# A change to a kernel

A Trainium2 kernel in Tile. Each change is traced through the code before it is run; then its result is given, and at the end why.

## The inputs

From the reference program:

~~~python
D_MODEL = 1024
BATCH = 1
SEQ = 256
DEPTH = 2
FOX_HEADS = 8
FOX_HEAD_DIM = 64
FOX_WIDTH = FOX_HEADS * FOX_HEAD_DIM
MLA_HEADS = 8
MLA_NOPE_DIM = 64
MLA_ROPE_DIM = 32
MLA_V_DIM = 64
MLA_WIDTH = MLA_HEADS * MLA_V_DIM
D_MIX = FOX_WIDTH + MLA_WIDTH
Q_LORA_RANK = 256
KV_LORA_RANK = 128
ROPE_THETA = 10000.0
IN_WIDTH = 3 * FOX_WIDTH + FOX_HEADS + Q_LORA_RANK + KV_LORA_RANK + MLA_ROPE_DIM
Q_BLOCK = 128
N_GROUPS = 8
EXPERTS_PER_GROUP = 4
N_EXPERTS = N_GROUPS * EXPERTS_PER_GROUP
TOP_K_IN_GROUP = 2
D_EXPERT = 256
EXPERT_BLOCK = 128
NORM_EPS = 1e-6
CONV_CH = D_MODEL // 2
CONV_WIDTH = 31
DIFF_QK_DIM = 64
DIFF_V_DIM = 2 * DIFF_QK_DIM
DIFF_HEADS = D_MODEL // 256
MOBA_HEAD_DIM = 64
MOBA_HEADS = D_MODEL // 128
MOBA_BLOCK = 256
MOBA_TOPK = 3
MOBA_Q_CHUNK = 32
ATTN_Q_BLOCK = 128
D_FF = 4 * D_MODEL
N_BRANCHES = 3
LN_EPS = 1e-5
NEG = -1e30
DEEPNORM_ALPHA = (2.0 * DEPTH) ** 0.25
DEEPNORM_BETA = (8.0 * DEPTH) ** -0.25
COLS_CONV = 2 * CONV_CH
def setup_inputs(seed=0):
    out = dict(first_inputs(seed))
    for name, value in second_inputs(seed + 1).items():
        if name != "x":
            out[name + "_2"] = value
    return out
def setup_inputs(seed=0):
    import zlib
    import numpy as np
    out = dict(_drawn_inputs(seed))
    spreads = {}
    factors = {'q_norm': 4.126,
     'final_norm': 2.898,
     'b_gate_2': 8.0,
     'conv_b_2': 8.0,
     'conv_ln_g_2': 44.344,
     'conv_ln_b_2': 46.475,
     'lam_q1_2': 8.0,
     'lam_k1_2': 8.0,
     'lam_q2_2': 64.0,
     'lam_k2_2': 64.0,
     'diff_subln_g_2': 50.204,
     'b_ff1_2': 7.959,
     'b_ff2_2': 2.894}
    for name, (base, spread) in spreads.items():
        noise = np.random.default_rng([zlib.crc32(name.encode()), seed]).standard_normal(out[name].shape)
        drawn = base * np.exp(spread * noise) if base else spread * noise
        out[name] = __import__('jax').numpy.asarray(drawn.astype(out[name].dtype))
    for name, factor in factors.items():
        out[name] = (out[name] * factor).astype(out[name].dtype)
    return out
~~~

## The kernel

This version passes the check below. Parts that the changes do not touch are left out, as marked.

~~~python
import math
from contextlib import ExitStack
import concourse.bass as bass
import concourse.tile as tile
from concourse import mybir
F32 = mybir.dt.float32
F32R = mybir.dt.float32r
BF16 = mybir.dt.bfloat16
I32 = mybir.dt.int32
AF = mybir.ActivationFunctionType
ALU = mybir.AluOpType
AX = mybir.AxisListType
PSUM = bass.MemoryType.PSUM
P = 128
S = 256
NT = 2
D = 1024
NK = 8
DEPTH = 2
NEG = -1e30
N_RING1 = 5
OVERFLOW_AFTER = 3
CAP = 64
ONCE = ("XG1", "OT", "yy")
FOX_TAGS = "aaaaaaaa"
N_AHEAD = 8
M_FIRST = 5
N_STAGE1 = 4
N_STAGE2 = 5
CONV_FILL = 1
N_EARLY = 3
ALPHA = (2.0 * DEPTH) ** 0.25
RSQRT_MAGIC = float(0x5F3759DF)
RSQRT_S = 1.00088
ROUND_MAGIC = 12582912.0
def layout(*items):
    off, o = {}, 0
    for name, n in items:
        off[name] = (o, n)
        o += n
    return off, o
# ... lines 42 to 46 left out
LR, WR = layout(("cos", 256), ("sin", 256), ("cosq", 256), ("sinq", 256))
# ... lines 48 to 51 left out
class Ctx:
    def __init__(self, tc, es, na):
# ... lines 54 to 57 left out
        self.const = es.enter_context(tc.tile_pool(name="const", bufs=1))
        self.ring = es.enter_context(tc.tile_pool(name="ring", bufs=na))
        self.slots = [(self.ring, "w")] * na
        self.ps = es.enter_context(tc.tile_pool(name="ps", bufs=4, space=PSUM))
        self.stage = None
# ... lines 63 to 66 left out
    def pa(self, shape=(P, 512), dt=F32):
        return self._ps("a", shape, dt)
    def pb(self, shape=(P, 512), dt=F32):
        return self._ps("b", shape, dt)
    def _ps(self, tag, shape, dt):
        self.n += 1
        return self.ps.tile(list(shape), dt, tag=tag, name=f"ps{tag}{self.n}")
    def t(self, pool, shape, dt=F32, tag="", bufs=None):
        self.n += 1
        return pool.tile(list(shape), dt, tag=tag, name=f"{tag}_{self.n}", bufs=bufs)
    def prefetch(self, items):
        self.fifo += [self._load(src, n) for src, n in items]
    def load(self, src, n):
        return self.fifo.pop(0) if self.fifo else self._load(src, n)
    def _load(self, src, n):
        pool, tag, *once = self.slots.pop(0)
        if not once:
            self.slots.append((pool, tag))
        w = self.t(pool, [P, 2048], F32, tag)
        shape = src.shape
        dst = w[:, 0:n]
        if len(shape) == 3:
            dst = dst.rearrange("p (a b) -> p a b", a=shape[1])
        self.nc.sync.dma_start(dst, src)
        return w
    def split_w(self, w, n, after=()):
        wh = self.t(self.stage, [P, 512], F32R, "wh")
        wl = self.t(self.stage, [P, 512], F32R, "wl")
        with ExitStack() as es:
            for i in after:
                es.enter_context(self.tc.issue_after(i.ins))
            self.nc.scalar.activation(wh[:, 0:n], w, AF.Copy)
            lo = self.nc.vector.tensor_tensor(wl[:, 0:n], w, wh.bitcast(F32)[:, 0:n], op=ALU.subtract)
        if self.filler:
            with self.tc.issue_after(lo.ins):
                self.fill(self.fill_n)
        return wh, wl
    def fill(self, n):
        for _ in range(min(n, len(self.filler))):
            self.filler.pop(0)()
    def mm3(self, out, lh, ll, rh, rl, start, stop):
        mm = self.nc.tensor.matmul
        mm(out, lh, rh, start=start, stop=False, skip_group_check=True)
        mm(out, lh, rl, start=False, stop=False, skip_group_check=True)
        mm(out, ll, rh, start=False, stop=stop, skip_group_check=True)
    def proj_T(self, chunks, xh, xl, nk, tag="a", after=(), early=N_EARLY):
        out = [self._ps(tag, (P, 2, S), F32) for _ in range(2)]
        kc = nk // len(chunks)
        for k in range(nk):
            w = chunks[k // kc]
            o = (k % kc) * 512
            wh, wl = self.split_w(w[:, o:o + 512], 512, after if k >= early else ())
            for f in range(4):
                self.mm3(out[f // 2][:, f % 2, :], wh[:, f * P:(f + 1) * P], wl[:, f * P:(f + 1) * P],
                         xh[:, k, :], xl[:, k, :], start=(k == 0 and f % 2 == 0), stop=(k == nk - 1))
        return out
    def proj_N(self, chunks, xh, xl, nk, n=512):
        out = [self.pa() for _ in range(NT)]
        kc = nk // len(chunks)
        for k in range(nk):
            w = chunks[k // kc]
            o = (k % kc) * n
            wh, wl = self.split_w(w[:, o:o + n], n)
            for t in range(NT):
                ts = slice(t * P, (t + 1) * P)
                self.mm3(out[t][:, 0:n], xh[:, k, ts], xl[:, k, ts], wh[:, 0:n], wl[:, 0:n],
                         start=(k == 0), stop=(k == nk - 1))
        return out
    def proj_rows(self, acc, chunk, k0, nkc, xh, xl, nk, late=True):
        def one(t, kk, dh, wh, wl):
            k, ts = k0 + kk, slice(t * P, (t + 1) * P)
            self.mm3(acc[t][dh], xh(k)[:, ts], xl(k)[:, ts], wh, wl, start=(k == 0), stop=(k == nk - 1))
# ... lines 139 to 151 left out
    def rsqrt(self, pool, out, var, n, mul=None, add=None):
        v = self.nc.vector
        if mul is None:
            xs = var
        else:
            xs = self.t(pool, [P, n], F32, "rsx")
            v.tensor_scalar(xs, var, mul, add, op0=ALU.mult, op1=ALU.add)
        yi = self.t(pool, [P, n], I32, "rsi")
        v.tensor_scalar(yi, xs.bitcast(I32), -0.5, RSQRT_MAGIC, op0=ALU.mult, op1=ALU.add)
        xm = self.t(pool, [P, n], F32, "rsm")
        v.tensor_scalar(xm, xs, -0.5 * RSQRT_S, None, op0=ALU.mult)
        x2 = self.t(pool, [P, n], F32, "rs2")
        v.tensor_scalar(x2, xs, math.sqrt(3 / 8), None, op0=ALU.mult)
        def squared(y, x):
            tt = self.t(pool, [P, n], F32, "rst")
            if n <= 2:
                for i in range(n):
                    v.scalar_tensor_tensor(tt[:, i:i + 1], y[:, i:i + 1], x[:, i:i + 1], y[:, i:i + 1],
                                           op0=ALU.mult, op1=ALU.mult)
            else:
                v.tensor_tensor(tt, y, y, op=ALU.mult)
                v.tensor_tensor(tt, tt, x, op=ALU.mult)
            return tt
        y0 = yi.bitcast(F32)
        y1 = self.t(pool, [P, n], F32, "rsy")
        v.scalar_tensor_tensor(y1, squared(y0, xm), 1.5 * RSQRT_S, y0, op0=ALU.add, op1=ALU.mult)
        tt = squared(y1, x2)
        v.scalar_tensor_tensor(tt, tt, -1.25 / math.sqrt(3 / 8), tt, op0=ALU.add, op1=ALU.mult)
        v.scalar_tensor_tensor(out, tt, 1.875, y1, op0=ALU.add, op1=ALU.mult)
    def copy(self, out, in_, scale=None):
        self.flip ^= 1
        if self.flip:
            if scale is None:
                self.nc.scalar.activation(out, in_, AF.Copy)
            else:
                self.nc.scalar.activation(out, in_, AF.Copy, scale=scale)
        else:
            if scale is None:
                self.nc.vector.tensor_copy(out, in_)
            else:
                self.nc.vector.tensor_scalar(out, in_, scale, None, op0=ALU.mult)
    def transposes(self, dst, srcs):
        for d, s in zip(dst, srcs):
            self.nc.tensor.transpose(d, s, self.ident[0:s.shape[0], 0:s.shape[0]])
    def scores(self, q, k, extra=None, tag="b"):
        mm = self.nc.tensor.matmul
# ... lines 198 to 208 left out
    def softmax(self, pool, s, sums):
        e = self.t(pool, [P, 3 * P], F32, "e", bufs=4)
        nm = self.t(pool, [P, 2], F32, "nm")
        for qt in range(2):
            c = slice(0, P) if qt == 0 else slice(P, 3 * P)
            self.nc.vector.tensor_reduce(nm[:, qt:qt + 1], s[:, c], axis=AX.X, op=ALU.max, negate=True)
        for qt in range(2):
            c = slice(0, P) if qt == 0 else slice(P, 3 * P)
            self.nc.scalar.activation(e[:, c], s[:, c], AF.Exp, bias=nm[:, qt:qt + 1], accum_out=sums[qt])
        return e
    def eT(self, pool, e, tag="b"):
        pt = self._ps(tag, (P, 512), F32)
        self.transposes([pt[:, i * P:(i + 1) * P] for i in range(3)],
                        [e[:, i * P:(i + 1) * P] for i in range(3)])
        et = self.t(pool, [P, 3 * P], F32, "et")
        self.copy(et, pt[:, 0:3 * P])
        return et
    def pv(self, outs, et, v, first):
        mm = self.nc.tensor.matmul
        mm(outs[0], et[:, 0:P], v[0], start=first[0], stop=True, skip_group_check=True)
        mm(outs[1], et[:, P:2 * P], v[0], start=first[1], stop=False, skip_group_check=True)
        mm(outs[1], et[:, 2 * P:3 * P], v[1], start=False, stop=True, skip_group_check=True)
def bc(ap, shape):
    return ap.to_broadcast(list(shape))
def load_ident(c, A):
    nc = c.nc
    c.p0 = c.t(c.const, [P, W0], F32, "p0")
    c.p1 = c.t(c.const, [P, W1], F32, "p1")
    c.ident = part(c.p0, L0, "ident")
    nc.scalar.dma_start(c.p0, A["pack0"])
    warm = c.t(c.const, [P, 1], F32, "warm")
    nc.gpsimd.memset(warm, 0.0)
    nc.scalar.activation(warm, warm, AF.Exp)
def part(tile_, off, name):
    o, n = off[name]
    return tile_[:, o:o + n]
def load_consts(c, A):
    c.nc.sync.dma_start(c.p1, A["pack1"])
    c.tri, c.ones = part(c.p1, L1, "tri"), part(c.p1, L1, "ones")
    for tag in ("identb", "maskb", "trib", "onesb"):
        setattr(c, tag, c.t(c.const, [P, P], BF16, tag))
def cast_consts(c):
    v = c.nc.vector
    v.tensor_copy(c.identb, c.ident)
    v.tensor_copy(c.maskb, part(c.p1, L1, "mask"))
    v.tensor_copy(c.trib, c.tri)
    v.tensor_copy(c.onesb, c.ones)
def hilo_T(c, pool, xn, xh, xl, gain, bias=None):
    nc = c.nc
    for k2 in range(4):
        pt = c.pb((P, 2, S))
        for t in range(NT):
            c.transposes([pt[:, j, t * P:(t + 1) * P] for j in range(2)],
                         [xn[:, t, 2 * k2 + j::8] for j in range(2)])
        for j in range(2):
            k = 2 * k2 + j
            if bias is None:
                hi = nc.scalar.activation(xh[:, k, :], pt[:, j, :], AF.Copy, scale=gain[:, k:k + 1])
                lo = nc.vector.scalar_tensor_tensor(xl[:, k, :], pt[:, j, :], gain[:, k:k + 1],
                                                    xh.bitcast(F32)[:, k, :], op0=ALU.mult, op1=ALU.subtract)
            else:
                f = c.t(pool, [P, S], F32, "hlf")
                hi = nc.scalar.activation(f, pt[:, j, :], AF.Identity, scale=gain[:, k:k + 1], bias=bias[:, k:k + 1])
                nc.vector.tensor_copy(xh[:, k, :], f)
                lo = nc.vector.tensor_tensor(xl[:, k, :], f, xh.bitcast(F32)[:, k, :], op=ALU.subtract)
    return hi, lo
# ... lines 275 to 281 left out
    for dh, ds_ in enumerate(halves):
# ... lines 283 to 286 left out
    junk = c.t(pool, [P, D], BF16, "lnj", bufs=1)
    nc.scalar.activation(junk, y[:, 0, :], AF.Square, bias=nm[0], accum_out=q)
    st = c.t(pool, [P, 2, 6], F32, "bnst")
    for dh, ds_ in enumerate(halves):
# ... lines 291 to 298 left out
def layer_norm_hat(c, pool, acc, res, y):
    nm, r = layer_norm_stats(c, pool, acc, res, y)
    nr = c.t(pool, [P, 1], F32, "lnnr")
    c.nc.vector.tensor_tensor(nr, nm[0], r[0], op=ALU.mult)
    hat = c.nc.scalar.activation(y[:, 0, :], y[:, 0, :], AF.Identity, scale=r[0], bias=nr)
    last = c.nc.vector.tensor_scalar(y[:, 1, :], y[:, 1, :], nm[1], r[1], op0=ALU.add, op1=ALU.mult)
    return last, hat
# ... lines 306 to 311 left out
    def get(name, i=0, n=None):
        o, n0 = L2[name + "0"]
        return pk[:, o + i:o + i + (n or n0)]
# ... lines 315 to 319 left out
    def col(name, i):
        return get(name, i, 1)
    def vectors():
        v.tensor_scalar(cw, cw, 0.5, None, op0=ALU.mult)
        v.tensor_scalar(bg, bg, 0.5, None, op0=ALU.mult)
        v.tensor_scalar(sg_g, sg_g, 1.0 - lam_init, None, op0=ALU.mult)
    def lam():
        lpr = c.t(lp, [P, 2, 64], F32, "lpr")
        v.tensor_tensor(lpr, lqk[:, 0::2, :], lqk[:, 1::2, :], op=ALU.mult)
        lsum = c.t(lp, [P, 2], F32, "lsum")
        v.tensor_reduce(lsum, lpr, axis=AX.X, op=ALU.add)
        lexp = c.t(lp, [P, 2], F32, "lexp")
        s.activation(lexp, lsum, AF.Exp)
        v.tensor_tensor(nlam, lexp[:, 1:2], lexp[:, 0:1], op=ALU.subtract)
        v.tensor_scalar(nlam, nlam, lam_init, None, op0=ALU.subtract)
    return dict(vectors=vectors, lam=lam, col=col, cw=cw, bg=bg, sg_g=sg_g, nlam=nlam,
                ln1=(get("ln1_g_2"), get("ln1_b_2")), ln2=(get("ln2_g_2"), get("ln2_b_2")))
def second_layer(c, l, A, V, nxt, xin, xh, xl, last_out, after):
    nc, tc = c.nc, c.tc
    v, s, g, te = nc.vector, nc.scalar, nc.gpsimd, nc.tensor
    mm = te.matmul
    W = A["w_in_2"][l]
    def wcols(col, w, n):
        return [c.load(w[kk * 512:(kk + 1) * 512, col:col + 512].rearrange("(k p) f -> p k f", p=P), 2048)
                for kk in range(n // 512)]
    def wcols8(col, w):
        r = w.rearrange("(p k) f -> p k f", k=8)
        return [c.load(r[:, 4 * kk:4 * kk + 4, col:col + 512], 2048) for kk in range(2)]
    col, cw, bg, sg_g, nlam = (V[n] for n in ("col", "cw", "bg", "sg_g", "nlam"))
    mh, ml = xh, xl
    with ExitStack() as e2:
        ap_ = e2.enter_context(tc.tile_pool(name=f"ap{l}", bufs=1))
        wk = e2.enter_context(tc.tile_pool(name=f"wk{l}", bufs=2))
        c.stage = e2.enter_context(tc.tile_pool(name=f"st{l}", bufs=N_STAGE2))
# ... lines 354 to 369 left out
        def v_proj(col0, tag):
            out = c.t(ap_, [P, NT, 512], F32, tag)
            pp = c.proj_N(wcols8(col0, W), xh, xl, NK)
            for t in range(NT):
                s.activation(out[:, t, :], pp[t], AF.Copy)
            return out
# ... lines 376 to 404 left out
        def tap(f, w_):
            def emit():
                if w_ == 0:
                    s.activation(co[:, f, :], hc[:, f, 0:S], AF.Identity, scale=cw[:, 0, f:f + 1],
                                 bias=col("conv_b_2", f))
                else:
                    v.scalar_tensor_tensor(co[:, f, :], hc[:, f, w_:w_ + S], cw[:, w_, f:f + 1], co[:, f, :],
                                           op0=ALU.mult, op1=ALU.add)
            return emit
# ... lines 414 to 537 left out
        acc = [[c.pa() for _ in range(2)] for _ in range(NT)]
# ... lines 539 to 541 left out
    with ExitStack() as e2:
        ap_ = e2.enter_context(tc.tile_pool(name=f"fp{l}", bufs=1))
        wk = e2.enter_context(tc.tile_pool(name=f"fw{l}", bufs=2))
        c.stage = e2.enter_context(tc.tile_pool(name=f"fs{l}", bufs=N_STAGE2))
        def brow(name):
            t_ = c.t(ap_, [P, D], F32, "b_" + name)
            nc.scalar.dma_start(t_, A[name][l].partition_broadcast(P))
            return t_
        g1, b1, b2, g2, b2_ = [brow(n) for n in ("ln1_g_2", "ln1_b_2", "b_ff2_2", "ln2_g_2", "ln2_b_2")]
        y = c.t(ap_, [P, NT, D], F32, "y")
        after = layer_norm_hat(c, wk, acc, xin, y)
        hilo_T(c, wk, y, xh, xl, *V["ln1"])
        def ff1(f4, after=()):
# ... lines 555 to 569 left out
        def ff2(f4, hid):
            for cc in range(2):
                r0 = f4 * 512 + cc * 256
                w = c.load(A["w_ff2_2"][l][r0:r0 + 256, :].rearrange("(k p) f -> p k f", p=P), 2048)
                c.proj_rows(acc, w, 4 * f4 + 2 * cc, 2, lambda k: hid[0][:, k - 4 * f4, :],
                            lambda k: hid[1][:, k - 4 * f4, :], 32)
        hid = ff1(0, after)
        acc = [[c.pa() for _ in range(2)] for _ in range(NT)]
# ... lines 578 to 598 left out
        if last_out is None:
            after = layer_norm_hat(c, wk, acc, y, yn)
            hilo_T(c, wk, yn, xh, xl, *V["ln2"])
            def residual():
                for t in range(NT):
                    v.tensor_tensor(xin[:, t, :], yn[:, t, :], g2, op=ALU.mult)
                    v.tensor_tensor(xin[:, t, :], xin[:, t, :], b2_, op=ALU.add)
# ... lines 606 to 615 left out
def rope_consts(c, A, pool):
    t = c.t(pool, [P, WR], F32, "rope")
    c.nc.scalar.dma_start(t, A["packr"])
    c.cos, c.sin, c.cosq, c.sinq = (part(t, LR, n) for n in LR)
def second_block(c, A, h, acc, ss, out):
    nc, tc = c.nc, c.tc
    v = nc.vector
    with ExitStack() as es:
        xp = es.enter_context(tc.tile_pool(name="xp", bufs=1))
        lp = es.enter_context(tc.tile_pool(name="lp", bufs=DEPTH))
        V = [layer_vectors(c, l, A, lp) for l in range(DEPTH)]
# ... lines 627 to 629 left out
        with ExitStack() as e2:
            wk = e2.enter_context(tc.tile_pool(name="fnw", bufs=2))
# ... lines 632 to 655 left out
    def rows(a):
        return np.broadcast_to(np.asarray(a, f32)[None, :], (P, len(a)))
# ... lines 658 to 666 left out
    def per_partition(a):
        return a.reshape(P, -1)
    def per_chunk(a):
        return np.moveaxis(a.reshape(-1, P), 0, 1)
    def everywhere(a):
        return np.broadcast_to(a.reshape(1, -1), (P, a.size))
# ... lines 673 to 686 left out
def position_tables(c, pool, pi_):
# ... lines 688 to 700 left out
    hi = 3.1415925
    cosF = c.t(c.const, [P, NT, 32], F32, "cosF")
    sinF = c.t(c.const, [P, NT, 32], F32, "sinF")
    r = c.t(pool, [P, NT, 16], F32, "angr")
    v.tensor_scalar(r, ang, hi, -hi, op0=ALU.min, op1=ALU.max)
# ... lines 706 to 716 left out
NC_ = 424
def latent_cols(A, l):
    Wr = A["w_in"][l].rearrange("(p k) f -> p k f", k=8)
    return [(Wr[:, 4 * kk:4 * kk + 4, 1536:1536 + NC_], 4 * NC_) for kk in range(2)]
def first_params(c, l):
    V = {name: part(c.p1, L1, f"{name}{l}")
         for name in ("q_norm", "kv_norm", "ffn_norm", "fox_out_norm", "mla_out_norm", "b_f")}
    V["attn_norm"] = part(c.p1, L1, "attn_norm1") if l else part(c.p0, L0, "attn_norm0")
    V["wr"] = part(c.p1, L1, f"wr{l}").rearrange("p (k f) -> p k f", k=8)
    return V
def first_mixer(c, l, A, V, h, ss, xh, xl, qp, kp, xp):
    nc, tc = c.nc, c.tc
    v, s, g = nc.vector, nc.scalar, nc.gpsimd
    mm = nc.tensor.matmul
    W = A["w_in"][l]
    Wr = W.rearrange("(p k) f -> p k f", k=8)
    def wc(col, n=512):
        return [c.load(Wr[:, 4 * kk:4 * kk + 4, col:col + n], 4 * n) for kk in range(2)]
    with ExitStack() as es:
        ap_ = es.enter_context(tc.tile_pool(name=f"mp{l}", bufs=1))
        wk = es.enter_context(tc.tile_pool(name=f"mw{l}", bufs=2))
        c.stage = es.enter_context(tc.tile_pool(name=f"ms{l}", bufs=N_STAGE1))
        gcol, qn, bf = V["attn_norm"], V["q_norm"], V["b_f"]
        last = hilo_T(c, wk, h, xh, xl, gcol)
        if l == 0:
            with tc.issue_after(last[0].ins):
                for t in range(NT):
                    for dh in range(2):
                        square_sums(c, h, ss, t, dh)
        pp = c.proj_N([c.load(*x_) for x_ in latent_cols(A, l)], xh, xl, NK, NC_)
        r = rstd_of(c, wk, ss, ap_)
        cp = c.t(ap_, [P, NT, NC_], F32, "fv")
        for t in range(NT):
            cp_last = s.activation(cp[:, t, :], pp[t][:, 0:NC_], AF.Copy, scale=r[:, t:t + 1])
        def latent(c0, n, gain, eps, tag):
            nk = n // P
            sq = c.t(wk, [P, NT], F32, "lss")
            for t in range(NT):
                junk = c.t(wk, [P, 256], BF16, "ljunk", bufs=1)
                s.activation(junk[:, 0:n], cp[:, t, c0:c0 + n], AF.Square, accum_out=sq[:, t:t + 1])
            rr = c.t(wk, [P, NT], F32, "lrr")
            c.rsqrt(wk, rr, sq, NT, 1.0 / n, eps)
            for t in range(NT):
                v.tensor_scalar(cp[:, t, c0:c0 + n], cp[:, t, c0:c0 + n], rr[:, t:t + 1], None, op0=ALU.mult)
            hl = c.t(ap_, [P, 2, nk, S], F32R, tag)
            oh, ol = hl[:, 0], hl[:, 1]
            pt = c.pb((P, nk, S))
            for k in range(nk):
                c.transposes([pt[:, k, t * P:(t + 1) * P] for t in range(NT)],
                             [cp[:, t, c0 + k:c0 + n:nk] for t in range(NT)])
            for k in range(nk):
                s.activation(oh[:, k, :], pt[:, k, :], AF.Copy, scale=gain[:, k:k + 1])
                last = v.scalar_tensor_tensor(ol[:, k, :], pt[:, k, :], gain[:, k:k + 1], oh.bitcast(F32)[:, k, :],
                                              op0=ALU.mult, op1=ALU.subtract)
            return oh, ol, last
        cqh, cql, _ = latent(8, 256, qn, 1e-6, "fk")
        ckh, ckl, lat_last = latent(264, 128, V["kv_norm"], 1e-6, "ck")
        dg = c.t(wk, [P, NT, P], F32, "osq", bufs=1)
        for t in range(NT):
            v.tensor_scalar(dg[:, t, :], c.ident, r[:, t:t + 1], None, op0=ALU.mult)
        pr = c.pb((P, S))
        for t in range(NT):
            mm(pr[:, t * P:(t + 1) * P], c.ones, dg[:, t, :], start=(t == 0), stop=True, skip_group_check=True)
        rrow = c.t(ap_, [P, S], F32, "rrow")
        v.tensor_copy(rrow, pr)
        def fox_T(col, tag, scale):
            out = c.t(ap_, [P, 4, S], F32, tag)
            pp = c.proj_T(wc(col), xh, xl, NK)
            for b in range(2):
                v.scalar_tensor_tensor(out[:, 2 * b:2 * b + 2, :], pp[b], scale, bc(rrow.unsqueeze(1), (P, 2, S)),
                                       op0=ALU.mult, op1=ALU.mult)
            return out
        fq = fox_T(0, "fq", 0.125)
        if l == 0:
            with tc.issue_after(cp_last.ins), tc.issue_after(lat_last.ins):
                V["vectors"]()
                c.cosF, c.sinF = position_tables(c, ap_, V["pos"])
# ... lines 794 to 809 left out
        pd = c.pb((P, NT, 8))
        mm(pd[:, 0, :], c.tri, lf[:, 0, :], start=True, stop=True, skip_group_check=True)
        mm(pd[:, 1, :], c.tri, lf[:, 1, :], start=True, stop=False, skip_group_check=True)
        mm(pd[:, 1, :], c.ones, lf[:, 0, :], start=False, stop=True, skip_group_check=True)
        dd = c.t(wk, [P, NT, 8], F32, "dd", bufs=1)
        v.tensor_copy(dd, pd)
# ... lines 816 to 834 left out
            pq = [c.pa() for _ in range(NT)]
            for k in range(2):
                wh, wl = c.split_w(w[:, k * 768 + c0:k * 768 + c0 + n], n)
                for t in range(NT):
                    ts = slice(t * P, (t + 1) * P)
                    c.mm3(pq[t][:, 0:n], cqh[:, k, ts], cql[:, k, ts], wh[:, 0:n], wl[:, 0:n],
                          start=(k == 0), stop=(k == 1))
            for t in range(NT):
                c.copy(ql[:, t, c0:c0 + n], pq[t][:, 0:n])
        qT = c.t(ap_, [96, 8, S], F32, "qT")
        for t in range(NT):
            qv = ql[:, t, :].rearrange("p (h e) -> p h e", h=8)
            rq = c.t(wk, [P, 8, 32], F32, "rq", bufs=1)
            v.tensor_tensor(rq[:, :, 0:16], qv[:, :, 80:96], bc(c.sinF[:, t, 0:16].unsqueeze(1), (P, 8, 16)), op=ALU.mult)
            v.tensor_tensor(rq[:, :, 16:32], qv[:, :, 64:80], bc(c.sinF[:, t, 16:32].unsqueeze(1), (P, 8, 16)), op=ALU.mult)
            v.tensor_tensor(qv[:, :, 64:96], qv[:, :, 64:96], bc(c.cosF[:, t, :].unsqueeze(1), (P, 8, 32)), op=ALU.mult)
            v.tensor_tensor(qv[:, :, 64:96], qv[:, :, 64:96], rq, op=ALU.add)
        for hg in range(2):
            for t in range(NT):
                qv = ql[:, t, :].rearrange("p (h e) -> p h e", h=8)
                pt = c.pb((P, 4, P))
                c.transposes([pt[0:96, i, :] for i in range(4)], [qv[:, 4 * hg + i, :] for i in range(4)])
                c.copy(qT[:, 4 * hg:4 * hg + 4, t * P:(t + 1) * P], pt[0:96], scale=96.0 ** -0.5)
        w = c.load(A["w_ukv"][l], 1024)
        kT = c.t(ap_, [96, 8, S], F32, "kT")
# ... lines 860 to 882 left out
        def heads(br):
# ... lines 884 to 903 left out
            def finish(hg):
                pof = po[hg].rearrange("p a b d -> p (a b) d")
                sf = sums[hg].rearrange("p a b -> p (a b)")
                sq = c.t(wk, [P, 8, 64], F32, "osq", bufs=1)
                s.activation(sq, pof, AF.Square)
                e2 = c.t(wk, [P, 8], F32, "oe2")
# ... lines 910 to 937 left out
        fv = c.t(ap_, [P, NT, 512], F32, "fv")
        pp = c.proj_N(wc(1024), xh, xl, NK)
        for t in range(NT):
            s.activation(fv[:, t, :], pp[t], AF.Copy, scale=r[:, t:t + 1])
        c.slots.insert(0, (xp, "x1l"))
        for i in range(8):
            if M_FIRST + i < 8:
                mla(M_FIRST + i)
            fox(i, FOX_TAGS[i])
            if M_FIRST + i == 5 or (i == 0 and M_FIRST > 5):
                mla_finish(0)
            if M_FIRST + i == 8:
# ... lines 950 to 953 left out
        for br in (1, 0):
            hi, lo = oT[br]
            Wo = A["w_o"][l][br * 512:(br + 1) * 512, :].rearrange("(k p) f -> p k f", p=P)
            for dh in range(2):
# ... lines 958 to 960 left out
                ws = [c.split_w(w[:, k * 512:(k + 1) * 512], 512) for k in range(4)]
                with ExitStack() as e2:
                    if br and dh:
                        e2.enter_context(tc.issue_after(c.last_score.ins))
                    for t in range(NT):
                        ts = slice(t * P, (t + 1) * P)
                        for k, (wh, wl) in enumerate(ws):
                            c.mm3(out[t], hi[:, k, ts], lo[:, k, ts], wh, wl, start=(k == 0), stop=(k == 3))
                for t in range(NT):
                    v.tensor_tensor(h[:, t, ds_], out[t], h[:, t, ds_], op=ALU.add)
    c.slots.append((xp, "x1h"))
def rstd_of(c, pool, ss, keep=None):
    m = c.t(pool, [P, NT], F32, "rsm2")
    c.nc.vector.tensor_tensor(m, ss[:, :, 0], ss[:, :, 1], op=ALU.add)
    r = c.t(keep or pool, [P, NT], F32, "rstd")
    c.rsqrt(pool, r, m, NT, 1.0 / D, 1e-6)
    return r
def residual_and_squares(c, acc, h, ss):
    v, s = c.nc.vector, c.nc.scalar
    for dh in range(2):
        ds_ = slice(dh * 512, (dh + 1) * 512)
        s.activation(h[:, 0, ds_], acc[0][dh], AF.Copy)
        v.tensor_copy(h[:, 1, ds_], acc[1][dh])
    for t in range(NT):
        for dh in range(2):
            square_sums(c, h, ss, t, dh)
def rstd_of_halves(c, pool, acc):
    v = c.nc.vector
    sm = c.t(pool, [P, 2], F32, "rhs")
    st = c.t(pool, [P, 2, 6], F32, "rhst")
    mv = c.t(pool, [P, 2], F32, "rhmv")
    m = c.t(pool, [P, NT], F32, "rhm")
    for dh in range(2):
        junk = c.t(c.const, [P, 512], BF16, "junk", bufs=1)
        c.nc.scalar.activation(junk, acc[0][dh], AF.Square, accum_out=sm[:, dh:dh + 1])
        v.bn_stats(st[:, dh, :], acc[1][dh])
    v.bn_aggr(mv, st)
    v.tensor_scalar(m[:, 0:1], sm[:, 0:1], sm[:, 1:2], 1.0 / D, op0=ALU.add, op1=ALU.mult)
    v.scalar_tensor_tensor(m[:, 1:2], mv[:, 0:1], mv[:, 0:1], mv[:, 1:2], op0=ALU.mult, op1=ALU.add)
    r = c.t(pool, [P, NT], F32, "rstd")
    c.rsqrt(pool, r, m, NT, 1.0, 1e-6)
    return r
def square_sums(c, h, ss, t, dh):
    junk = c.t(c.const, [P, 512], BF16, "junk", bufs=1)
    c.nc.scalar.activation(junk, h[:, t, dh * 512:(dh + 1) * 512], AF.Square, accum_out=ss[:, t, dh:dh + 1])
def first_moe(c, l, A, V, h, ss):
    nc, tc = c.nc, c.tc
    v, s, g = nc.vector, nc.scalar, nc.gpsimd
    mm = nc.tensor.matmul
    with ExitStack() as es:
        ap_ = es.enter_context(tc.tile_pool(name=f"ep{l}", bufs=1))
        wk = es.enter_context(tc.tile_pool(name=f"ew{l}", bufs=2))
        gcol, wr = V["ffn_norm"], V["wr"]
        xg = c.t(ap_, [P, NT, NK, P], F32, "xgt")
        xsh = c.t(ap_, [P, NT, NK, P], F32R, "xsh")
        xsl = c.t(ap_, [P, NT, NK, P], F32R, "xsl")
        pl = c.pa((P, NT, 40))
        for t in range(NT):
# ... lines 1019 to 1025 left out
        for t in range(NT):
            for k in range(NK):
                mm(pl[:, t, :], xg[:, t, k, :], wr[:, k, :], start=(t == 0 and k == 0), stop=(k == NK - 1),
                   skip_group_check=True)
        def hk(t):
            return h[:, t, :].rearrange("p (q k) -> p k q", k=8)
        def split_low(t, kh):
            ks = slice(4 * kh, 4 * kh + 4)
            v.tensor_tensor(xsl[:, t, ks], hk(t)[:, ks], xsh.bitcast(F32)[:, t, ks], op=ALU.subtract)
        with tc.issue_after(ev.ins), tc.issue_after(ea.ins):
            for kh in range(2):
                for t in range(NT):
                    ks = slice(4 * kh, 4 * kh + 4)
                    s.activation(xsh[:, t, ks], hk(t)[:, ks], AF.Copy)
                    if kh == 0:
                        split_low(t, 0)
            for t in range(NT):
                for dh in range(2):
                    square_sums(c, h, ss, t, dh)
        def tl(n, tag, dt=F32):
            return c.t(ap_, [P, NT, n], dt, tag)
        def first_max(x, n, iota, oh, mx, tag):
            v.tensor_reduce(mx, x, axis=AX.X, op=ALU.max)
            eq = tl(n, tag + "e")
            v.tensor_tensor(eq, x, bc(mx.unsqueeze(2), (P, NT, n)), op=ALU.is_equal)
            ib = bc(iota.unsqueeze(1), (P, NT, n))
            v.tensor_tensor(eq, eq, ib, op=ALU.mult)
            mn = c.t(ap_, [P, NT], F32, tag + "m")
            v.tensor_reduce(mn, eq, axis=AX.X, op=ALU.min)
            v.tensor_tensor(oh, bc(mn.unsqueeze(2), (P, NT, n)), ib, op=ALU.is_equal)
        gm = part(c.p1, L1, "gm")
# ... lines 1057 to 1060 left out
        pc = c.pb((P, 3, 8))
        mm(pc[:, 0, :], c.trib, oh[:, 0, :], start=True, stop=True, skip_group_check=True)
        mm(pc[:, 1, :], c.trib, oh[:, 1, :], start=True, stop=False, skip_group_check=True)
        mm(pc[:, 1, :], c.onesb, oh[:, 0, :], start=False, stop=True, skip_group_check=True)
        mm(pc[:, 2, :], c.onesb, oh[:, 0, :], start=True, stop=False, skip_group_check=True)
        mm(pc[:, 2, :], c.onesb, oh[:, 1, :], start=False, stop=True, skip_group_check=True)
        rk = c.t(ap_, [P, NT], F32, "rk")
        tk = tl(8, "tk")
# ... lines 1069 to 1072 left out
        OH = c.t(ap_, [P, NT, 8, CAP], F32R, "OH")
        for gh in range(2):
            if gh:
                with tc.issue_after(oh_last.ins):
                    for t in range(NT):
                        split_low(t, 1)
# ... lines 1079 to 1083 left out
        XG = []
        def gather(gh):
            XG.append(c.t(ap_, [P, NK, 4, CAP], F32, f"XG{gh}"))
            for k2 in range(4):
                px = c.pb((P, 2, 4, CAP))
                for j in range(2):
                    k = 2 * k2 + j
                    for t in range(NT):
                        for i, x_ in enumerate((xsh, xsl)):
                            mm(px[:, j], x_[:, t, k, :], OH[:, t, 4 * gh:4 * gh + 4],
                               start=(t == 0 and i == 0 and j == 0), stop=(t == 1 and i == 1), skip_group_check=True)
                for j in range(2):
                    k = 2 * k2 + j
                    if j:
                        s.activation(XG[gh][:, k], px[:, j], AF.Copy, scale=gcol[:, k:k + 1])
                    else:
                        v.tensor_scalar(XG[gh][:, k], px[:, j], gcol[:, k:k + 1], None, op0=ALU.mult)
        gather(0)
        OT = []
# ... lines 1103 to 1106 left out
        def gates():
            r = rstd_of(c, wk, ss, ap_)
            lg = c.t(ap_, [P, NT, 40], F32, "lg")
            v.tensor_tensor(lg, pl, bc(r.unsqueeze(2), (P, NT, 40)), op=ALU.mult)
            v.tensor_tensor(gmax, gmax, r, op=ALU.mult)
            v.tensor_copy(cnt, pc[:, 2, :])
            ex = tl(8, "ex")
            v.tensor_tensor(ex, lg[:, :, 0:8], bc(gmax.unsqueeze(2), (P, NT, 8)), op=ALU.subtract)
            s.activation(ex, ex, AF.Exp)
            gw = c.t(ap_, [P, NT], F32, "gw")
            v.tensor_reduce(gw, ex, axis=AX.X, op=ALU.add)
            v.reciprocal(gw, gw)
            il = tl(4, "il")
            for t in range(NT):
                tm = c.t(wk, [P, 8, 4], F32, "tm")
                v.tensor_tensor(tm, lg[:, t, 8:40].rearrange("p (g e) -> p g e", g=8),
                                bc(oh[:, t, :].unsqueeze(2), (P, 8, 4)), op=ALU.mult)
                v.tensor_reduce(il[:, t, :], tm.rearrange("p g e -> p e g"), axis=AX.X, op=ALU.add)
            s1, s2 = tl(4, "s1"), tl(4, "s2")
            m1, m2 = c.t(ap_, [P, NT], F32, "m1"), c.t(ap_, [P, NT], F32, "m2")
            first_max(il, 4, em, s1, m1, "f1")
            v.scalar_tensor_tensor(il, s1, NEG, il, op0=ALU.mult, op1=ALU.add)
            first_max(il, 4, em, s2, m2, "f2")
            v.tensor_tensor(m2, m2, m1, op=ALU.subtract)
            s.activation(m2, m2, AF.Exp)
            v.tensor_scalar(m1, m2, 1.0, None, op0=ALU.add)
            v.reciprocal(m1, m1)
            v.tensor_tensor(m1, m1, gw, op=ALU.mult)
            v.tensor_tensor(m2, m2, m1, op=ALU.mult)
            for t in range(NT):
                v.tensor_scalar(s1[:, t, :], s1[:, t, :], m1[:, t:t + 1], None, op0=ALU.mult)
                v.scalar_tensor_tensor(gate[:, t, 0:4], s2[:, t, :], m2[:, t:t + 1], s1[:, t, :],
                                       op0=ALU.mult, op1=ALU.add)
            v.tensor_scalar(gate[:, :, 4], r, 0.5, None, op0=ALU.mult)
            for j in range(2):
                v.tensor_copy(gp[:, :, j, 0:2], gate[:, :, j:4:2])
                v.tensor_copy(gp[:, :, j, 2:3], gate[:, :, 4:5])
        def slot_gates(gi):
            pgt = c.pb((P, 3))
            for j in range(2):
                for t in range(NT):
                    mm(pgt[64 * j:64 * j + 64, :], OHf[:, t, gi, :], gp[:, t, j, :], start=(t == 0), stop=(t == 1),
                       skip_group_check=True)
            v.tensor_copy(gs[:, gi, :], pgt)
            sq = c.t(wk, [P, 1], F32, "gsq")
            v.scalar_tensor_tensor(sq, gs[:, gi, 2:3], 2.0, gs[:, gi, 2:3], op0=ALU.mult, op1=ALU.mult)
            v.tensor_scalar(gs[:, gi, 0:2], gs[:, gi, 0:2], sq, None, op0=ALU.mult)
        def one_hots_T():
            OHs = c.t(ap_, [P, NT, 4, 2, CAP], F32, "xgt")
            OT.append(c.t(ap_, [P, 2, 4, S], F32R, "OT"))
            yy.append(c.t(ap_, [P, 2, 2, 512], F32R, "yy"))
            for t in range(NT):
                g.tensor_copy(OHs[:, t, :, 0, :], OHf[:, t, 1::2, :])
                g.tensor_copy(OHs[:, t, :, 1, :], OHf[:, t, 0::2, :])
            for sw in range(2):
                for gq in range(2):
                    pt = c.pb((P, 2, S))
                    for j in range(2):
                        gp = 2 * gq + j
                        c.transposes([pt[:, j, t * P:(t + 1) * P] for t in range(NT)],
                                     [(OHs[:, t, gp] if sw else OHf[:, t, 2 * gp:2 * gp + 2]).rearrange("p a b -> p (a b)")
                                      for t in range(NT)])
                    v.tensor_copy(OT[0][:, sw, 2 * gq:2 * gq + 2, :], pt)
        up_src, down_src = [], []
        for n in range(16):
            es2 = [2 * n, 2 * n + 1]
            up_src.append([(A[nm][l, e].rearrange("(p k) f -> p k f", k=8), 2048)
                           for nm in ("w_gate", "w_up") for e in es2])
            down_src.append([(A["w_down"][l, e].rearrange("(p k) f -> p k f", k=2), 2048) for e in es2])
        order = [up_src[0]]
        for n in range(16):
            order += up_src[n + 1:n + 2] + [down_src[n]]
        order = [x_ for o in order for x_ in o]
        acc, hs, py = [None], {}, {}
        up_last, yy = [None], []
        c.slots += [(ap_, tag, 1) for tag in ONCE]
        def load_next():
            return c.load(*order.pop(0))
        def experts_up(n):
            gi, pr = divmod(n, 2)
            wg0, wg1, wu0, wu1 = [load_next() for _ in range(4)]
            ph = c.pb()
            for i, w in enumerate(((wg0, wg1), (wu0, wu1))):
                for k in range(NK):
                    for j in range(2):
                        mm(ph[64 * j:64 * j + 64, i * 256:(i + 1) * 256], XG[gi // 4][:, k, gi % 4, :],
                           w[j][:, k * 256:(k + 1) * 256], start=(i == 0 and k == 0), stop=(k == NK - 1),
                           skip_group_check=True)
            if n == 0:
                with tc.issue_after(oh_last.ins):
                    gates()
            if pr == 0:
                slot_gates(gi)
            th = c.t(wk, [P, 256], F32, "th")
            s.activation(th, ph[:, 0:256], AF.Tanh, scale=gs[:, gi, 2:3])
            v.scalar_tensor_tensor(th, th, 1.0, ph[:, 0:256], op0=ALU.add, op1=ALU.mult)
            hs[n] = c.t(wk, [P, 2, P], F32, "hs")
            up_last[0] = v.scalar_tensor_tensor(
                hs[n].rearrange("p a b -> p b a"), th.rearrange("p (b a) -> p b a", a=2), gs[:, gi, pr:pr + 1],
                ph[:, 256:512].rearrange("p (b a) -> p b a", a=2), op0=ALU.mult, op1=ALU.mult)
        def experts_down(n):
            gi, pr = divmod(n, 2)
            wd = [load_next() for _ in range(2)]
            if pr == 0:
                py[gi] = c.pb()
            pt = c.pb((P, 2, P))
            x_ = hs.pop(n)
            c.transposes([pt[:, i, :] for i in range(2)], [x_[:, i, :] for i in range(2)])
            ht = c.t(wk, [P, 2, P], F32, "ht")
            c.copy(ht, pt)
            for j in range(2):
                for i in range(2):
                    for dh in range(2):
                        mm(py[gi][64 * dh:64 * dh + 64, :], ht[:, i, 64 * j:64 * j + 64],
                           wd[j][:, i * D + dh * 512:i * D + dh * 512 + 512],
                           start=(pr == 0 and j == 0 and i == 0), stop=(pr == 1 and j == 1 and i == 1),
                           skip_group_check=True)
        def scatter(gi):
            if gi == 0:
                acc[0] = [[c.pa() for _ in range(2)] for _ in range(NT)]
            yh, yl = [yy[0][:, gi % 2, i, :] for i in range(2)]
            s.activation(yh, py[gi], AF.Copy)
            v.tensor_tensor(yl, py[gi], yh.bitcast(F32), op=ALU.subtract)
            for t in range(NT):
                for dh in range(2):
                    for i, y_ in enumerate((yh, yl)):
                        d_ = slice(64 * dh, 64 * dh + 64)
                        mm(acc[0][t][dh], OT[0][d_, (gi + dh) % 2, gi // 2, t * P:(t + 1) * P], y_[d_, :],
                           start=(gi == 0 and i == 0), stop=(gi == 7 and i == 1))
        experts_up(0)
        for n in range(16):
            gi = n // 2
            if n < 15:
                experts_up(n + 1)
# ... lines 1241 to 1244 left out
            if n % 2:
                scatter(gi)
            if n == 2 * OVERFLOW_AFTER + 1:
                c.prefetch(order[:N_AHEAD])
                moe_overflow(c, l, A, h, oh, rk, cnt, gate, gcol, up_last[0], ap_)
            if n == 13:
                for t in range(NT):
                    for dh in range(2):
                        mm(acc[0][t][dh], c.ident, h[:, t, dh * 512:(dh + 1) * 512], start=False, stop=False,
                           skip_group_check=True)
    return acc[0]
def overflow_rounds(c, wk, oh, rk, cnt, after):
# ... lines 1257 to 1259 left out
        def steps(x, shape, tag):
            o = c.t(wk, shape, F32, tag)
            v.tensor_scalar(o, x, CAP - 0.5, None, op0=ALU.is_gt)
            for m in (2, 3):
                t_ = c.t(wk, shape, F32, tag + "t")
                v.tensor_scalar(t_, x, m * CAP - 0.5, None, op0=ALU.is_gt)
                v.tensor_tensor(o, o, t_, op=ALU.add)
            return o
# ... lines 1268 to 1284 left out
        v.tensor_tensor(tb, oh, bc(base.unsqueeze(1), (P, NT, 8)), op=ALU.mult)
# ... lines 1286 to 1291 left out
        slot = c.t(wk, [P, NT], F32, "slot")
# ... lines 1293 to 1304 left out
def moe_overflow(c, l, A, h, oh, rk, cnt, gate, gcol, after, ap_):
    nc, tc = c.nc, c.tc
    v, s = nc.vector, nc.scalar
    mm = nc.tensor.matmul
    iota = part(c.p1, L1, "iota")[:, 0:CAP]
    with ExitStack() as es:
        wk = es.enter_context(tc.tile_pool(name=f"ov{l}", bufs=1))
        ci, rid, slot, cr = overflow_rounds(c, wk, oh, rk, cnt, after)
# ... lines 1313 to 1315 left out
        X = b_[:, 0:NK * CAP].rearrange("p (k s) -> p k s", k=NK)
        yo = b_[0:64, NK * CAP:NK * CAP + D]
        rounds = nc.values_load(ci[0:1, 0:1], min_val=0, max_val=3)
        with tc.For_i(0, rounds, 1) as r:
# ... lines 1320 to 1344 left out
            for e in range(4):
                ph = c.pb()
                for i, nm in enumerate(("w_gate", "w_up")):
                    src = A[nm][l, bass.ds(gv * 4 + e, 1)].rearrange("o (p k) f -> p (o k) f", k=8)
                    for kh in range(2):
                        w = wts[kh]
                        nc.sync.dma_start(w.rearrange("p (k f) -> p k f", k=4), src[:, 4 * kh:4 * kh + 4, :])
                        for k in range(4 * kh, 4 * kh + 4):
                            o = (k - 4 * kh) * 256
                            mm(ph[0:64, i * 256:(i + 1) * 256], X[:, k, :], w[:, o:o + 256],
                               start=(k == 0), stop=(k == NK - 1), skip_group_check=True)
                th = c.t(wk, [64, 256], F32, "oth")
                s.activation(th, ph[0:64, 0:256], AF.Tanh, scale=gs[:, 4:5])
                v.scalar_tensor_tensor(th, th, 1.0, ph[0:64, 0:256], op0=ALU.add, op1=ALU.mult)
                hs = c.t(wk, [64, 256], F32, "ohs")
                v.scalar_tensor_tensor(hs, th, gs[:, e:e + 1], ph[0:64, 256:512], op0=ALU.mult, op1=ALU.mult)
                pt = c.pb((P, 2, CAP))
                c.transposes([pt[:, i, :] for i in range(2)], [hs[:, i::2] for i in range(2)])
# ... lines 1363 to 1365 left out
                for i in range(2):
                    w = wts[i]
                    nc.sync.dma_start(w, src[:, i, :])
                    for dh in range(2):
                        mm(py[dh][0:64, :], ht[:, i, :], w[:, dh * 512:dh * 512 + 512],
                           start=(e == 0 and i == 0), stop=(e == 3 and i == 1), skip_group_check=True)
            for dh in range(2):
                ds_ = slice(dh * 512, (dh + 1) * 512)
# ... lines 1374 to 1379 left out
def first_block(c, A, h, ss):
    nc, tc = c.nc, c.tc
    v = nc.vector
    with ExitStack() as es:
        fp = es.enter_context(tc.tile_pool(name="fp", bufs=1))
        c.slots += [(es.enter_context(tc.tile_pool(name="ring1", bufs=N_RING1)), "w")] * N_RING1
        xp = es.enter_context(tc.tile_pool(name="x1p", bufs=1))
# ... lines 1387 to 1390 left out
        V = [first_params(c, l) for l in range(DEPTH)]
# ... lines 1392 to 1398 left out
        def vectors():
            cast_consts(c)
            for V_ in V:
                v.tensor_tensor(V_["wr"], V_["wr"], bc(V_["ffn_norm"].unsqueeze(2), (P, 8, 40)), op=ALU.mult)
        V[0]["vectors"] = vectors
        for l in range(DEPTH):
            c.slots = [x_ for x_ in c.slots if x_[0] is not xp]
            xh = c.t(xp, [P, NK, S], F32R, "x1h")
            xl = c.t(xp, [P, NK, S], F32R, "x1l")
            first_mixer(c, l, A, V[l], h, ss, xh, xl, qp, kp, xp)
            acc = first_moe(c, l, A, V[l], h, ss)
            if l < DEPTH - 1:
                residual_and_squares(c, acc, h, ss)
        c.slots = [x_ for x_ in c.slots if x_[0] is c.ring]
    return acc
_DIRECT = ["x", "positions", "w_in", "w_uq", "w_ukv", "w_o", "w_gate", "w_up", "w_down", "final_norm", "w_in_2",
           "w_conv_out_2", "w_diff_out_2", "w_moba_out_2", "w_o_2", "ln1_g_2", "ln1_b_2", "w_ff1_2", "w_ff2_2",
           "b_ff2_2", "ln2_g_2", "ln2_b_2"]
def kernel_body(tc, A, out):
    with ExitStack() as es:
        c = Ctx(tc, es, 6)
        hp = es.enter_context(tc.tile_pool(name="hp", bufs=1))
        h = c.t(hp, [P, NT, D], F32, "h")
        for t in range(NT):
            tc.nc.sync.dma_start(h[:, t, :], A["x"][0, t * P:(t + 1) * P, :])
        load_ident(c, A)
        ss = c.t(hp, [P, NT, 2], F32, "ss")
        acc = first_block(c, A, h, ss)
        second_block(c, A, h, acc, ss, out.rearrange("o s d -> (o s) d"))
def kernel(**inputs):
    import numpy as _np
# ... lines 1430 to 1433 left out
    for name, a in {**{n: _np.ascontiguousarray(inputs[n]) for n in _DIRECT}, **packs(inputs)}.items():
        arrays[f"in_{name}_dram"] = a
        A[name] = nc.dram_tensor(f"in_{name}_dram", a.shape, mybir.dt.from_np(a.dtype), kind="ExternalInput").ap()
    out = nc.dram_tensor("out_0_dram", (1, S, D), F32, kind="ExternalOutput").ap()
    with tile.TileContext(nc) as tc:
        kernel_body(tc, A, out)
    r = _run(nc, [arrays], core_ids=[0])
    return r.results[0]["out_0_dram"]
~~~

## The check

Each version is built for the chip and then run in the instruction-level simulator with its race detector on. The run must end, and the outputs must be finite and agree with the reference within bounds. A version can fail by a data race, a semaphore race, a deadlock, NaN or inf, wrong values, a read of memory that it has not written, or a refusal by the build. The simulator fills memory that was never written with NaN and refuses most reads of bytes that still belong to an earlier tile. Tile gives a tile its slot at its first write; tiles of one tag take their slots in the order in which the code first writes them, while other ready work may be reordered; a deadlock over slots is found when the kernel is built.

## Change 1, to the kernel above

~~~diff
--- before.py
+++ after.py
@@ -18,10 +18,10 @@
 NK = 8
 DEPTH = 2
 NEG = -1e30
-N_RING1 = 5
+N_RING1 = 6
 OVERFLOW_AFTER = 3
 CAP = 64
-ONCE = ("XG1", "OT", "yy")
+ONCE = ("XG1", "OT")
 FOX_TAGS = "aaaaaaaa"
 N_AHEAD = 8
 M_FIRST = 5
@@ -738,11 +738,10 @@
         c.stage = es.enter_context(tc.tile_pool(name=f"ms{l}", bufs=N_STAGE1))
         gcol, qn, bf = V["attn_norm"], V["q_norm"], V["b_f"]
         last = hilo_T(c, wk, h, xh, xl, gcol)
-        if l == 0:
-            with tc.issue_after(last[0].ins):
-                for t in range(NT):
-                    for dh in range(2):
-                        square_sums(c, h, ss, t, dh)
+        with tc.issue_after(last[0].ins):
+            for t in range(NT):
+                for dh in range(2):
+                    square_sums(c, wk, h, ss, t, dh)
         pp = c.proj_N([c.load(*x_) for x_ in latent_cols(A, l)], xh, xl, NK, NC_)
         r = rstd_of(c, wk, ss, ap_)
         cp = c.t(ap_, [P, NT, NC_], F32, "fv")
@@ -752,7 +751,7 @@
             nk = n // P
             sq = c.t(wk, [P, NT], F32, "lss")
             for t in range(NT):
-                junk = c.t(wk, [P, 256], BF16, "ljunk", bufs=1)
+                junk = c.t(wk, [P, 256], BF16, "osq", bufs=1)
                 s.activation(junk[:, 0:n], cp[:, t, c0:c0 + n], AF.Square, accum_out=sq[:, t:t + 1])
             rr = c.t(wk, [P, NT], F32, "lrr")
             c.rsqrt(wk, rr, sq, NT, 1.0 / n, eps)
@@ -844,7 +843,7 @@
         qT = c.t(ap_, [96, 8, S], F32, "qT")
         for t in range(NT):
             qv = ql[:, t, :].rearrange("p (h e) -> p h e", h=8)
-            rq = c.t(wk, [P, 8, 32], F32, "rq", bufs=1)
+            rq = c.t(wk, [P, 8, 32], F32, "osq", bufs=1)
             v.tensor_tensor(rq[:, :, 0:16], qv[:, :, 80:96], bc(c.sinF[:, t, 0:16].unsqueeze(1), (P, 8, 16)), op=ALU.mult)
             v.tensor_tensor(rq[:, :, 16:32], qv[:, :, 64:80], bc(c.sinF[:, t, 16:32].unsqueeze(1), (P, 8, 16)), op=ALU.mult)
             v.tensor_tensor(qv[:, :, 64:96], qv[:, :, 64:96], bc(c.cosF[:, t, :].unsqueeze(1), (P, 8, 32)), op=ALU.mult)
@@ -975,15 +974,12 @@
     r = c.t(keep or pool, [P, NT], F32, "rstd")
     c.rsqrt(pool, r, m, NT, 1.0 / D, 1e-6)
     return r
-def residual_and_squares(c, acc, h, ss):
+def residual(c, acc, h):
     v, s = c.nc.vector, c.nc.scalar
     for dh in range(2):
         ds_ = slice(dh * 512, (dh + 1) * 512)
         s.activation(h[:, 0, ds_], acc[0][dh], AF.Copy)
         v.tensor_copy(h[:, 1, ds_], acc[1][dh])
-    for t in range(NT):
-        for dh in range(2):
-            square_sums(c, h, ss, t, dh)
 def rstd_of_halves(c, pool, acc):
     v = c.nc.vector
     sm = c.t(pool, [P, 2], F32, "rhs")
@@ -991,7 +987,7 @@
     mv = c.t(pool, [P, 2], F32, "rhmv")
     m = c.t(pool, [P, NT], F32, "rhm")
     for dh in range(2):
-        junk = c.t(c.const, [P, 512], BF16, "junk", bufs=1)
+        junk = c.t(pool, [P, 512], BF16, "junk", bufs=1)
         c.nc.scalar.activation(junk, acc[0][dh], AF.Square, accum_out=sm[:, dh:dh + 1])
         v.bn_stats(st[:, dh, :], acc[1][dh])
     v.bn_aggr(mv, st)
@@ -1000,8 +996,8 @@
     r = c.t(pool, [P, NT], F32, "rstd")
     c.rsqrt(pool, r, m, NT, 1.0, 1e-6)
     return r
-def square_sums(c, h, ss, t, dh):
-    junk = c.t(c.const, [P, 512], BF16, "junk", bufs=1)
+def square_sums(c, pool, h, ss, t, dh):
+    junk = c.t(pool, [P, 512], BF16, "osq", bufs=1)
     c.nc.scalar.activation(junk, h[:, t, dh * 512:(dh + 1) * 512], AF.Square, accum_out=ss[:, t, dh:dh + 1])
 def first_moe(c, l, A, V, h, ss):
     nc, tc = c.nc, c.tc
@@ -1041,7 +1037,7 @@
                         split_low(t, 0)
             for t in range(NT):
                 for dh in range(2):
-                    square_sums(c, h, ss, t, dh)
+                    square_sums(c, wk, h, ss, t, dh)
         def tl(n, tag, dt=F32):
             return c.t(ap_, [P, NT, n], dt, tag)
         def first_max(x, n, iota, oh, mx, tag):
@@ -1179,7 +1175,7 @@
         order = [x_ for o in order for x_ in o]
         acc, hs, py = [None], {}, {}
         up_last, yy = [None], []
-        c.slots += [(ap_, tag, 1) for tag in ONCE]
+        c.slots[-1:-1] = [(ap_, tag, 1) for tag in ONCE]
         def load_next():
             return c.load(*order.pop(0))
         def experts_up(n):
@@ -1187,11 +1183,10 @@
             wg0, wg1, wu0, wu1 = [load_next() for _ in range(4)]
             ph = c.pb()
             for i, w in enumerate(((wg0, wg1), (wu0, wu1))):
-                for k in range(NK):
-                    for j in range(2):
-                        mm(ph[64 * j:64 * j + 64, i * 256:(i + 1) * 256], XG[gi // 4][:, k, gi % 4, :],
-                           w[j][:, k * 256:(k + 1) * 256], start=(i == 0 and k == 0), stop=(k == NK - 1),
-                           skip_group_check=True)
+                for k, j in sorted(((k, j) for k in range(NK) for j in range(2)), key=lambda x_: x_[1] if n == 0 else x_[0]):
+                    mm(ph[64 * j:64 * j + 64, i * 256:(i + 1) * 256], XG[gi // 4][:, k, gi % 4, :],
+                       w[j][:, k * 256:(k + 1) * 256], start=(i == 0 and k == 0), stop=(k == NK - 1),
+                       skip_group_check=True)
             if n == 0:
                 with tc.issue_after(oh_last.ins):
                     gates()
@@ -1408,7 +1403,7 @@
             first_mixer(c, l, A, V[l], h, ss, xh, xl, qp, kp, xp)
             acc = first_moe(c, l, A, V[l], h, ss)
             if l < DEPTH - 1:
-                residual_and_squares(c, acc, h, ss)
+                residual(c, acc, h)
         c.slots = [x_ for x_ in c.slots if x_[0] is c.ring]
     return acc
 _DIRECT = ["x", "positions", "w_in", "w_uq", "w_ukv", "w_o", "w_gate", "w_up", "w_down", "final_norm", "w_in_2",
~~~

### Trace

1. Hunks in order.
 - `N_RING1` 5 to 6: pool `ring1`, tag "w", and the entries in `c.slots`. `ONCE` loses "yy".
 - `first_mixer`: `square_sums` runs on both layers, with `wk` as pool.
 - `latent`: junk moves from tag "ljunk" to "osq". `rq` moves from "rq" to "osq".
 - `residual_and_squares` becomes `residual`, without squares.
 - `rstd_of_halves`: junk moves from `c.const` to `pool`.
 - `square_sums`: new `pool` argument, tag "osq", bufs=1. The `first_moe` call passes `wk`.
 - `c.slots[-1:-1] = ...`: once-entries go before the last entry.
 - `experts_up`: matmul order is j-major for n == 0. The caller in `first_block` uses `residual(c, acc, h)`.

2. Does the slot list still give the once-tags to the right loads? `Ctx(tc, es, 6)` gives 6 ring entries and `ring1` adds 6, making 12. The mixer inserts `(xp, "x1l")` at 0; the next load pops it and appends it, since it carries no third element. The mixer's last statement is `c.slots.append((xp, "x1h"))`. The printed part of `first_moe` makes no load before the slice assignment, so the last entry is x1h. The list is then 12 + x1l = 13 entries, XG1 at index 13, OT at 14, x1h at 15. Before, it was 11 + x1l + x1h = 13 entries, XG1 at 13, OT at 14, yy at 15. The indices of XG1 and OT are unchanged.

3. Which loads are these? `experts_up(0)` takes 0-3, `experts_up(1)` 4-7, `experts_down(0)` 8-9, `experts_up(2)` 10-13, `experts_down(1)` 14-15. So XG1 holds `wu1` of n=2, OT holds `wd[0]` of n=1, x1h holds `wd[1]` of n=1. The weight tile of a once-tag must be first written in code before the real tile of its tag, or the two would wait on each other. The call sites of `gather(1)` and `one_hots_T` are left out (1241 to 1244), but their place against loads 13 and 14 is untouched by the diff. The suspicion that a once-tag slid past its real tile closes on the equal counts.

4. Tag "yy": only `yy.append(c.t(ap_, [P, 2, 2, 512], F32R, "yy"))` uses it now. Its first write is in `scatter`, with no earlier owner to release it. Its size was already 2·2·512·4 = 8192 bytes, the same as the weight tile, so the pool keeps its size.

5. Tag "x1h" at load 15: the earlier holder is `xh`, read by mixer projections (and possibly by mixer tiles in left-out lines, all earlier in code). Those readers depend only on loads issued earlier on the sync queue. It now comes later in the queue than before, which waits for less. At layer 1, `c.slots = [x_ for x_ in c.slots if x_[0] is not xp]` removes both xp entries, and the 96 moe loads have long consumed the once-entries. Hence layer 1 starts with 12 and repeats step 2. The new `x1h` tile is first written by `hilo_T` after the weights there are last read. After the block, `x_[0] is c.ring` leaves 6 entries against bufs=6.

6. `N_AHEAD` = 8 prefetches: rotation after the once-entries is now 14 slots instead of 13. `c.prefetch` pops 8 slots, and later `c.load` pops the fifo in the same order as `order.pop(0)`. More slots cannot create a new wait here. The weight tiles of `moe_overflow` are in left-out lines and are not altered.

7. Is `ss` written before every read on layer 1? `residual` writes h from acc; `hilo_T` reads h; then the four `square_sums` write `ss[:, t, dh:dh+1]` for (0,0), (0,1), (1,0), (1,1); then `rstd_of(c, wk, ss, ap_)` reads. All four columns are covered. `accum_out` adds over one instruction, as the Trainium skill states on ScalarE tables, so the values equal the former ones. The moe's `gates` reads of layer-0 `ss` are earlier in code and Tile orders the overwrite. `issue_after(last[0].ins)` names the last `hi` activation on ScalarE, which depends on transposes and h but on no square, so there is no cycle.

8. The "osq" tag in the mixer, bufs=1, in code order: four square junks, two latent junks, two more, `dg`, two `rq`, then the `sq` tiles in `finish`. Could a forced order invert two of them?
 - Latent junk needs `cp`, which needs `r`, which needs the squares: same direction.
 - `dg` is released by the `c.ones` matmuls into `pr`. Those wait on `dg`, `c.ones` and a "b" bank.
 - `rq` waits on `pr` matmuls and on `c.sinF`; on layer 0 `position_tables` is issued after `cp_last` and `lat_last`, both earlier.
 - `rq` t=0 is released by the final add before t=1.
 - `mla_finish` comes from the MLA heads, which need `qT`, built after `rq`.
 Every wait points backward. Whether left-out lines use "osq" elsewhere is not visible.

9. Contents and size of the shared slot: junk is 512 bf16 = 1024 bytes, or 256 bf16 = 512; `dg` 2·128·4 = 1024; `rq` 8·32·4 = 1024; `sq` 8·64·4 = 2048. The maximum was already 2048, so no growth. Each tile is written before being read: `rq` halves 0:16 and 16:32 are both written before the add, and junk outputs are never read.

10. In the moe, junk sits in `ew{l}` under "osq", inside the two `issue_after` blocks; all four writes are on ScalarE and only `accum_out` is read. `wk` is defined before. In `rstd_of_halves`, `pool` is already the source of `sm`, so the name exists.

11. The matmul order at n == 0. `sorted` is stable. With key `x_[1]` it yields (0,0)..(7,0), (0,1)..(7,1); with key `x_[0]` it yields (0,0),(0,1),(1,0).. as before. At i=0, j=0, k=0 start clears bits of the bank on partitions 0-63; j=0, k=1..7 accumulate. Then j=1, k=0 start falls on 64-127. Would that clear j=0's bits? The Trainium skill on PSUM gives the zero region as bank × written quadrants, so j=0 survives. At i=1, columns 256-511 have clear bits in both halves and k=0 overwrites, k=1..7 add. The sums keep the same k order.

12. Python: the generator's `k, j` do not clash; `n` in the lambda is used at once. Module-level `residual` and the nested `def residual()` in `second_layer` do not meet. All printed callers carry the new `square_sums` signature.

13. Space: `ring1` grows by 2048·4 = 8192 bytes in both the mixer and the moe. Const loses 1024 for junk, the mixer work pool loses 512 and 1024, the moe work pool gains 1024. Net growth is about 5.5 KiB in the mixer and 8 KiB in the moe. The widths of the packs, the `fp` pool and several mixer tiles are left out, so the total cannot be formed; the verdict cannot rest on it, and it stays the open risk.

14. Weighing: no fault on the printed lines. The riskiest access is the load into x1h and the once-tags, closed by the mixer's final `c.slots.append((xp, "x1h"))` with 13 entries ahead of XG1 as before. The new layer-1 squares are closed by `rstd_of` following them in code. The forecast is a pass, with a refusal for space as the main residual doubt.

Verdict before the run: it passes the check (chance of passing: 83 in 100).

### Result

The version passed the check.

## Why change 1 passed

A near version deadlocked:

~~~text
DeadlockException: Deadlock detected!
Tile yy_485_2097 (needed by I-2098, InstDMACopy from kernel.py::90) is waiting for a slot of tag 'yy' of pool 'ep0' (bufs=1); all of that tag's slots are held by yy_476_2054.
Tile w_513_2249 (needed by I-2250, InstDMACopy from kernel.py::90) is waiting for a slot of tag 'w' of pool 'ring' (bufs=6); all of that tag's slots are held by w_486_2099, w_487_2101, w_488_2103, w_492_2143, w_493_2145, w_511_2245.
Tile w_524_2311 (needed by I-2312, InstDMACopy from kernel.py::90) is waiting for a slot of tag 'w' of pool 'ring1' (bufs=6); all of that tag's slots are held by w_497_2161, w_498_2163, w_499_2165, w_500_2167, w_507_2218, w_510_2243.
[cut]
~~~

From that version to this one:

~~~diff
--- before.py
+++ after.py
@@ -22,5 +22,5 @@
 OVERFLOW_AFTER = 3
 CAP = 64
-ONCE = ("XG1", "OT", "yy")
+ONCE = ("XG1", "OT")
 FOX_TAGS = "aaaaaaaa"
 N_AHEAD = 8
@@ -1176,5 +1176,5 @@
         acc, hs, py = [None], {}, {}
         up_last, yy = [None], []
-        c.slots += [(ap_, tag, 1) for tag in ONCE]
+        c.slots[-1:-1] = [(ap_, tag, 1) for tag in ONCE]
         def load_next():
             return c.load(*order.pop(0))
@@ -1184,9 +1184,8 @@
             ph = c.pb()
             for i, w in enumerate(((wg0, wg1), (wu0, wu1))):
-                for k in range(NK):
-                    for j in range(2):
-                        mm(ph[64 * j:64 * j + 64, i * 256:(i + 1) * 256], XG[gi // 4][:, k, gi % 4, :],
-                           w[j][:, k * 256:(k + 1) * 256], start=(i == 0 and k == 0), stop=(k == NK - 1),
-                           skip_group_check=True)
+                for k, j in sorted(((k, j) for k in range(NK) for j in range(2)), key=lambda x_: x_[1] if n == 0 else x_[0]):
+                    mm(ph[64 * j:64 * j + 64, i * 256:(i + 1) * 256], XG[gi // 4][:, k, gi % 4, :],
+                       w[j][:, k * 256:(k + 1) * 256], start=(i == 0 and k == 0), stop=(k == NK - 1),
+                       skip_group_check=True)
             if n == 0:
                 with tc.issue_after(oh_last.ins):
~~~

`yy` is the fragile place. With `N_RING1 = 6` the moe starts with 12 ring entries and x1l, then x1h. The near version's `c.slots += [(ap_, tag, 1) for tag in ONCE]` puts x1h at index 13, XG1 at 14, OT at 15 and yy at 16. Loads 0-15 serve up 0, up 1, down 0, up 2 and down 1, so load 16 is `wg0` of `experts_up(3)`, called at n = 2. By then `scatter(0)` at n = 1 has written the real `yy` tile, and every scatter up to gi = 7 uses it.

The message shows this: `yy_485_2097`, a DMA copy, waits for `yy_476_2054`. The tiles w_486 to w_488 are likely the other three loads of `experts_up(3)`. Later scatters need those weights, so the cycle is closed; the two stuck `w` tiles likely follow from it.

The rule is the check's: a tag's tiles are first written in code order, and with one slot a later tile waits for the earlier one's release.

`ONCE = ("XG1", "OT")` takes that load out of `yy`. `c.slots[-1:-1]` keeps XG1 at 13 and OT at 14, as in the passing kernel, and x1h takes 15. With five `ring1` slots yy sat at 15, `wd[1]` of n = 1, which protected it.

On a chip. No chip run of this version is shown, and a pass in the simulator leaves that open.

The trace in hindsight. Steps 2 to 4 decided it. Their counts stand: 13 entries ahead of XG1, OT at 14, x1h at 15. Step 3 gives the right rule, weight tile first and real tile second, and step 4 sees that `yy` now has no weight tile. The trace did not work out that keeping yy with the old `c.slots +=` would move it to load 16, behind `scatter(0)`.

Step 5 is false in "which waits for less": x1h moves from 12 to 15, behind three more loads, and still waits for the same readers of `xh`.

Steps 3 (calls of `gather(1)` and `one_hots_T`) and 8 (`heads`, `finish`) rested on left-out lines. The result settles for this check the space doubt of step 13 and the "osq" slot order.

To carry over. When a slot is added to a rotating load list that also lends out single-use tags, recount which load each borrowed tag receives, and check that this load comes in code before the first write of the tag's real tile.
